# Splitting the per-token expert row gathers into two half-groups with their own semaphores, and interleaving the extra-token slots with the own-token slots

A Trainium2 kernel in raw Bass, reviewed for correctness before it was run.

## The reference

~~~python
import math
import jax
import jax.numpy as jnp
from jax import lax
import numpy as np
D_MODEL = 1024
BATCH = 1
SEQ = 512
DEPTH = 1
ATTN_HEADS = 8
HEAD_DIM = 64
ATTN_WIDTH = ATTN_HEADS * HEAD_DIM
MOBA_BLOCK = 256
MOBA_TOPK = 3
MOBA_QCHUNK = 128
REL_BUCKETS = 32
REL_MAX_DISTANCE = 2048
GMLP_WIDTH = D_MODEL // 2
GMLP_GROUPS = 8
GMLP_GROUP_DIM = GMLP_WIDTH // GMLP_GROUPS
GMLP_CHUNK = 128
PEER_HEADS = 8
PEER_NKEYS = 128
PEER_EXPERTS = PEER_NKEYS * PEER_NKEYS
PEER_QDIM = 128
PEER_HALF = PEER_QDIM // 2
PEER_TOPK = 16
PEER_TOKCHUNK = 128
IN_WIDTH = 3 * ATTN_WIDTH + 2 * GMLP_WIDTH + 2 * D_MODEL
NORM_EPS = 1e-6
NEG_INF = -1e30
kernel_name = "hybrid_moba_gmlp_peer_block"
def rms_norm(x, g):
    xf = x.astype(jnp.float32)
    y = xf * lax.rsqrt(jnp.mean(xf * xf, axis=-1, keepdims=True) + NORM_EPS)
    return (y * g.astype(jnp.float32)).astype(x.dtype)
def layer_norm(x, g, b):
    xf = x.astype(jnp.float32)
    mu = jnp.mean(xf, axis=-1, keepdims=True)
    xc = xf - mu
    var = jnp.mean(xc * xc, axis=-1, keepdims=True)
    y = xc * lax.rsqrt(var + NORM_EPS) * g.astype(jnp.float32) + b.astype(jnp.float32)
    return y.astype(x.dtype)
def t5_bucket(rel):
    max_exact = REL_BUCKETS // 2
    n = jnp.maximum(rel, 0)
    nf = jnp.maximum(n, max_exact).astype(jnp.float32)
    large = max_exact + (jnp.log(nf / max_exact) / math.log(REL_MAX_DISTANCE / max_exact)
                         * (REL_BUCKETS - max_exact)).astype(jnp.int32)
    large = jnp.minimum(large, REL_BUCKETS - 1)
    return jnp.where(n < max_exact, n, large)
def moba_attention(q, k, v, rel_bias):
    B, S, H, dh = q.shape
    nb = -(-S // MOBA_BLOCK)
    pad = nb * MOBA_BLOCK - S
    q = q.transpose(0, 2, 1, 3)
    k = jnp.pad(k.transpose(0, 2, 1, 3), ((0, 0), (0, 0), (0, pad), (0, 0)))
    v = jnp.pad(v.transpose(0, 2, 1, 3), ((0, 0), (0, 0), (0, pad), (0, 0)))
    kb = k.reshape(B, H, nb, MOBA_BLOCK, dh)
    vb = v.reshape(B, H, nb, MOBA_BLOCK, dh)
    scale = dh ** -0.5
    q_blk = jnp.arange(S) // MOBA_BLOCK
    n_slots = min(MOBA_TOPK, nb - 1)
    if n_slots > 0:
        k_mean = jnp.mean(kb.astype(jnp.float32), axis=3)
        score = jnp.einsum('bhsd,bhnd->bhsn', q.astype(jnp.float32), k_mean)
        fully_past = jnp.arange(nb)[None, :] < q_blk[:, None]
        score = jnp.where(fully_past, score, NEG_INF)
        _, sel = lax.top_k(score, n_slots)
    else:
        sel = jnp.zeros((B, H, S, 0), jnp.int32)
    sel_valid = jnp.arange(n_slots)[None, :] < q_blk[:, None]
    nc = S // MOBA_QCHUNK
    q_c = q.reshape(B, H, nc, MOBA_QCHUNK, dh).transpose(2, 0, 1, 3, 4)
    sel_c = sel.reshape(B, H, nc, MOBA_QCHUNK, n_slots).transpose(2, 0, 1, 3, 4)
    valid_c = sel_valid.reshape(nc, MOBA_QCHUNK, n_slots)
    rb = rel_bias.T.astype(jnp.float32)
    b_ix = jnp.arange(B)[:, None, None]
    h_ix = jnp.arange(H)[None, :, None]
    offs = jnp.arange(MOBA_BLOCK)
    def one_chunk(args):
        qc, selc, validc, ci = args
        q_pos = ci * MOBA_QCHUNK + jnp.arange(MOBA_QCHUNK)
        own = (ci * MOBA_QCHUNK) // MOBA_BLOCK
        k_own = lax.dynamic_index_in_dim(kb, own, axis=2, keepdims=False)
        v_own = lax.dynamic_index_in_dim(vb, own, axis=2, keepdims=False)
        rel = q_pos[:, None] - (own * MOBA_BLOCK + offs)[None, :]
        lg = (jnp.einsum('bhqd,bhkd->bhqk', qc, k_own).astype(jnp.float32) * scale
              + rb[:, t5_bucket(rel)])
        logits = [jnp.where(rel >= 0, lg, NEG_INF)]
        for j in range(n_slots):
            idx = selc[..., j]
            k_j = kb[b_ix, h_ix, idx]
            rel_j = q_pos[:, None] - (idx[..., None] * MOBA_BLOCK + offs)
            lg = (jnp.einsum('bhqd,bhqkd->bhqk', qc, k_j).astype(jnp.float32) * scale
                  + rb[h_ix[..., None], t5_bucket(rel_j)])
            logits.append(jnp.where(validc[:, j][:, None], lg, NEG_INF))
        p = jax.nn.softmax(jnp.concatenate(logits, axis=-1), axis=-1).astype(vb.dtype)
        out = jnp.einsum('bhqk,bhkd->bhqd', p[..., :MOBA_BLOCK], v_own)
        for j in range(n_slots):
            v_j = vb[b_ix, h_ix, selc[..., j]]
            out = out + jnp.einsum('bhqk,bhqkd->bhqd',
                                   p[..., (j + 1) * MOBA_BLOCK:(j + 2) * MOBA_BLOCK], v_j)
        return out
    out = lax.map(one_chunk, (q_c, sel_c, valid_c, jnp.arange(nc)))
    return out.transpose(1, 0, 3, 2, 4).reshape(B, S, H * dh)
def spatial_gating(z_u, z_v, ln_g, ln_b, w_s, b_s):
    B, S, _ = z_u.shape
    u = jax.nn.gelu(z_u)
    v = layer_norm(jax.nn.gelu(z_v), ln_g, ln_b)
    nch = S // GMLP_CHUNK
    vc = v.reshape(B, nch, GMLP_CHUNK, GMLP_GROUPS, GMLP_GROUP_DIM)
    causal = jnp.tril(jnp.ones((GMLP_CHUNK, GMLP_CHUNK), dtype=bool))
    w = jnp.where(causal, w_s, jnp.zeros((), w_s.dtype)).astype(v.dtype)
    mixed = jnp.einsum('gts,bnsgc->bntgc', w, vc) + b_s.T[:, :, None].astype(v.dtype)
    return u * mixed.reshape(B, S, GMLP_WIDTH)
def token_mixing(h, w_in, gmlp_ln_g, gmlp_ln_b, gmlp_w_s, gmlp_b_s, rel_bias,
                 w_branch_attn, w_branch_gmlp, w_out):
    B, S, _ = h.shape
    proj = h @ w_in
    a3 = 3 * ATTN_WIDTH
    cuts = [ATTN_WIDTH, 2 * ATTN_WIDTH, a3, a3 + GMLP_WIDTH, a3 + 2 * GMLP_WIDTH,
            a3 + 2 * GMLP_WIDTH + D_MODEL]
    q, k, v, z_u, z_v, g_attn, g_gmlp = jnp.split(proj, cuts, axis=-1)
    heads = (B, S, ATTN_HEADS, HEAD_DIM)
    y_attn = moba_attention(q.reshape(heads), k.reshape(heads), v.reshape(heads), rel_bias)
    y_gmlp = spatial_gating(z_u, z_v, gmlp_ln_g, gmlp_ln_b, gmlp_w_s, gmlp_b_s)
    merged = (jax.nn.sigmoid(g_attn) * (y_attn @ w_branch_attn)
              + jax.nn.sigmoid(g_gmlp) * (y_gmlp @ w_branch_gmlp))
    return merged @ w_out
def peer_ffn(h, w_query, sub_keys, expert_u, expert_v):
    B, S, D = h.shape
    T = B * S
    x = h.reshape(T, D)
    q = (x @ w_query).reshape(T, PEER_HEADS, 2, PEER_HALF).astype(jnp.float32)
    sk = sub_keys.astype(jnp.float32)
    s1 = jnp.einsum('thd,kd->thk', q[:, :, 0], sk[0])
    s2 = jnp.einsum('thd,kd->thk', q[:, :, 1], sk[1])
    v1, i1 = lax.top_k(s1, PEER_TOPK)
    v2, i2 = lax.top_k(s2, PEER_TOPK)
    cand = (v1[..., :, None] + v2[..., None, :]).reshape(T, PEER_HEADS, PEER_TOPK * PEER_TOPK)
    sc, flat = lax.top_k(cand, PEER_TOPK)
    e = (jnp.take_along_axis(i1, flat // PEER_TOPK, axis=-1) * PEER_NKEYS
         + jnp.take_along_axis(i2, flat % PEER_TOPK, axis=-1))
    g = jax.nn.softmax(sc, axis=-1).astype(h.dtype)
    nchunk = T // PEER_TOKCHUNK
    def one_chunk(args):
        xc, ec, gc = args
        u = expert_u[ec]
        a = jax.nn.gelu(jnp.einsum('cd,chkd->chk', xc, u))
        return jnp.einsum('chk,chkd->cd', gc * a, expert_v[ec])
    out = lax.map(one_chunk, (x.reshape(nchunk, PEER_TOKCHUNK, D),
                              e.reshape(nchunk, PEER_TOKCHUNK, PEER_HEADS, PEER_TOPK),
                              g.reshape(nchunk, PEER_TOKCHUNK, PEER_HEADS, PEER_TOPK)))
    return out.reshape(B, S, D)
def setup_inputs(seed: int = 0) -> dict:
    key = jax.random.key(seed)
    ks = jax.random.split(key, 24)
    f32 = jnp.float32
    L = DEPTH
    def nrm(k, shape, scale):
        return jax.random.normal(k, shape, f32) * scale
    return {
        "x": nrm(ks[0], (BATCH, SEQ, D_MODEL), 1.0),
        "c": nrm(ks[1], (BATCH, D_MODEL), 1.0),
        "ada_w": nrm(ks[2], (L, D_MODEL, 6 * D_MODEL), 0.5 * D_MODEL ** -0.5),
        "ada_b": nrm(ks[3], (L, 6 * D_MODEL), 0.02),
        "pre_g1": 1.0 + nrm(ks[4], (L, D_MODEL), 0.02),
        "post_g1": 1.0 + nrm(ks[5], (L, D_MODEL), 0.02),
        "w_in": nrm(ks[6], (L, D_MODEL, IN_WIDTH), D_MODEL ** -0.5),
        "gmlp_ln_g": 1.0 + nrm(ks[7], (L, GMLP_WIDTH), 0.02),
        "gmlp_ln_b": nrm(ks[8], (L, GMLP_WIDTH), 0.02),
        "gmlp_w_s": nrm(ks[9], (L, GMLP_GROUPS, GMLP_CHUNK, GMLP_CHUNK), GMLP_CHUNK ** -0.5),
        "gmlp_b_s": 1.0 + nrm(ks[10], (L, GMLP_GROUPS, GMLP_CHUNK), 0.02),
        "rel_bias": nrm(ks[11], (REL_BUCKETS, ATTN_HEADS), 0.5),
        "w_branch_attn": nrm(ks[12], (L, ATTN_WIDTH, D_MODEL), ATTN_WIDTH ** -0.5),
        "w_branch_gmlp": nrm(ks[13], (L, GMLP_WIDTH, D_MODEL), GMLP_WIDTH ** -0.5),
        "w_out": nrm(ks[14], (L, D_MODEL, D_MODEL), D_MODEL ** -0.5),
        "pre_g2": 1.0 + nrm(ks[15], (L, D_MODEL), 0.02),
        "post_g2": 1.0 + nrm(ks[16], (L, D_MODEL), 0.02),
        "peer_w_query": nrm(ks[17], (L, D_MODEL, PEER_HEADS * PEER_QDIM), D_MODEL ** -0.5),
        "peer_sub_keys": nrm(ks[18], (L, 2, PEER_NKEYS, PEER_HALF), PEER_HALF ** -0.5),
        "peer_u": nrm(ks[19], (L, PEER_EXPERTS, D_MODEL), D_MODEL ** -0.5),
        "peer_v": nrm(ks[20], (L, PEER_EXPERTS, D_MODEL), D_MODEL ** -0.5),
    }
def reference(x, c, ada_w, ada_b, pre_g1, post_g1, w_in, gmlp_ln_g, gmlp_ln_b,
              gmlp_w_s, gmlp_b_s, rel_bias, w_branch_attn, w_branch_gmlp, w_out,
              pre_g2, post_g2, peer_w_query, peer_sub_keys, peer_u, peer_v):
    cond = jax.nn.silu(c)
    for l in range(DEPTH):
        mod = cond @ ada_w[l] + ada_b[l]
        sh1, sc1, gt1, sh2, sc2, gt2 = jnp.split(mod[:, None, :], 6, axis=-1)
        h = rms_norm(x, pre_g1[l]) * (1.0 + sc1) + sh1
        y = token_mixing(h, w_in[l], gmlp_ln_g[l], gmlp_ln_b[l], gmlp_w_s[l], gmlp_b_s[l],
                         rel_bias, w_branch_attn[l], w_branch_gmlp[l], w_out[l])
        x = x + gt1 * rms_norm(y, post_g1[l])
        h = rms_norm(x, pre_g2[l]) * (1.0 + sc2) + sh2
        y = peer_ffn(h, peer_w_query[l], peer_sub_keys[l], peer_u[l], peer_v[l])
        x = x + gt2 * rms_norm(y, post_g2[l])
    return x
_drawn_inputs = setup_inputs
def setup_inputs(seed=0):
    import zlib
    import numpy as np
    out = dict(_drawn_inputs(seed))
    spreads = {}
    factors = {'gmlp_ln_g': 3.466, 'gmlp_ln_b': 3.648, 'gmlp_b_s': 2.87, 'post_g2': 8.0}
    for name, (base, spread) in spreads.items():
        noise = np.random.default_rng([zlib.crc32(name.encode()), seed]).standard_normal(out[name].shape)
        drawn = base * np.exp(spread * noise) if base else spread * noise
        out[name] = jnp.asarray(drawn.astype(out[name].dtype))
    for name, factor in factors.items():
        out[name] = (out[name] * factor).astype(out[name].dtype)
    return out
~~~

## The kernel before

This version passed the check below.

Parts that the change does not touch are left out, as marked.

~~~python
from contextlib import ExitStack
import math
import numpy as np
import concourse.bass as bass
from concourse import mybir
P = 128
D = 1024
S = 512
NT = S // P
KD = D // P
HALF = 512
H, DH = 8, 64
AW = H * DH
GW = D // 2
G, GD = 8, 64
BUCKETS, MAX_DIST = 32, 2048
PH, NK, QD = 8, 128, 128
TOPK = 16
EPS = 1e-6
NEG = -1e30
LOWEST = -3.0e38
F32 = mybir.dt.float32
F32R = mybir.dt.float32r
U32 = mybir.dt.uint32
ALU = mybir.AluOpType
ACT = mybir.ActivationFunctionType
AX = mybir.AxisListType.X
N_ADA, N_IN = 6 * D // HALF, (3 * AW + 2 * GW + 2 * D) // HALF
ADA_FIRST = 4
BLOCKS = [("in", b) for b in range(N_IN)] + [(kind, b) for kind in ("branch", "out") for b in range(2)]
BLOCK_NO = {block: n + ADA_FIRST - 1 for n, block in enumerate(BLOCKS)}
BLOCK_NO |= {("ada", b): b for b in range(ADA_FIRST - 1)}
RING = 3
GRP, XGRP = 4, 2
ORDER = (0, 4, 1, 5, 2, 3)
ROWS = GRP + XGRP
DT = NT - 1
EX = P // 2
DS = DT * P - EX
STEP = 4
N_STEP = NK // STEP
CORNER = 4
CANDS = CORNER * TOPK + (TOPK - CORNER) * CORNER
EARLY = 20
POOL_ROWS = 2
SLICES = [(0, 8), (8, 48), (48, 96), (96, NK)]
# ... lines 47 to 55 left out
GATE_BLK = 5
# ... lines 57 to 65 left out
def gates_before(h):
    at = 4 + 2 * h if h < 4 else 8 + h
    return gate_jobs(at, at + 1)
def gates_behind(h):
    return gate_jobs(5 + 2 * h, 6 + 2 * h) if h < 4 else []
JOBS = {}
# ... lines 72 to 91 left out
NORMS = [(0, t) for t in range(NT)] + [(1, 0), (1, 1), (2, 0), (2, 1), (1, 2), (1, 3), (2, 2), (2, 3)]
NORM_NO = {norm: n + 1 for n, norm in enumerate(NORMS)}
def build(nc, x, c, ada_w, ada_b, rows_g, w_in, ln_gb, w_s, b_s, rel, w_branch, w_out, w_query, keys,
  u_exp, u_by_key, v_exp, hot, ident_in, anti_in, out):
    bias_dram = nc.dram_tensor("bias_scratch", [H, 2 * S], F32, kind="Internal").ap()
    ctx = ExitStack()
    with ctx:
        def sb(name, shape, dt=F32):
            return ctx.enter_context(nc.sbuf_tensor(name, shape, dt))
        def sem(name):
            return ctx.enter_context(nc.semaphore(name))
# ... lines 103 to 222 left out
        banks = [ctx.enter_context(nc.psum_tensor(f"bank{i}", [P, HALF], F32)) for i in range(8)]
# ... lines 224 to 240 left out
        def group(kind):
            return [j for j in JOBS if j[0] == kind]
        x_in = [sem(f"x_in{t}") for t in range(NT)]
        c_in, ada_b_in, gains_in, ident_landed, ln_in, ws_in, bs_in = (
            sem(n) for n in ("c_in", "ada_b_in", "gains_in", "ident_landed", "ln_in", "ws_in", "bs_in"))
        ada_b2_in, gain1_in = sem("ada_b2_in"), sem("gain1_in")
        ada_in = [sem(f"ada_in{r}") for r in range(2)]
        hot_in, rel_in, rel_mask, bias_out, bias_in, keys_in = (
            sem(n) for n in ("hot_in", "rel_in", "rel_mask", "bias_out", "bias_in", "keys_in"))
        blk_in = [sem(f"blk_in{r}") for r in range(RING)]
        cond_exp, cond_ready, sq_ready, rstd_ready, pool_const, pool_chain, dve_chain = (
            sem(n) for n in ("cond_exp", "cond_ready", "sq_ready", "rstd_ready", "pool_const", "pool_chain",
                             "dve_chain"))
        h_ready, v_var, v_rs, v_normed, ws_masked, yg_ready, max_ready, exp_ready, p_ready = (
            sem(n) for n in ("h_ready", "v_var", "v_rs", "v_normed", "ws_masked", "yg_ready", "max_ready",
                             "exp_ready", "p_ready"))
        merged, x_new, h2_ready, idx_ready = (sem(n) for n in ("merged", "x_new", "h2_ready", "idx_ready"))
        wq_in, expd_ready, h2_hi_done, h2_lo_done, picks_ready, hot1_act, hot2_pool, hots_dve, apart_done = (
            sem(n) for n in ("wq_in", "expd_ready", "h2_hi_done", "h2_lo_done", "picks_ready", "hot1_act",
                             "hot2_pool", "hots_dve", "apart_done"))
        w_full, w_staged, picks_copied = sem("w_full"), sem("w_staged"), sem("picks_copied")
        picked, merge_read, own_gelu_done = (
            sem(n) for n in ("picked", "merge_read", "own_gelu_done"))
        w_stored = [sem(f"w_stored{i}") for i in range(2)]
        w_slice = [sem(f"w_slice{i}") for i in range(len(SLICES))]
        u_raw_in, v_raw_in, w_row_in = ([sem(f"{n}{q}") for q in range(STEP)]
                                        for n in ("u_raw_in", "v_raw_in", "w_row_in"))
        u_hi_done, u_lo_done, v_hi_done, v_lo_done, a_full, gel_done, gated_done, g_hi_done, g_lo_done, v_done = (
            sem(n) for n in ("u_hi_done", "u_lo_done", "v_hi_done", "v_lo_done", "a_full", "gel_done",
                             "gated_done", "g_hi_done", "g_lo_done", "v_done"))
        y_full, y_squared, y_normed = sem("y_full"), sem("y_squared"), sem("y_normed")
        h2x_out, h2x_in, ex_ready, ex_in, ex_placed = (
            sem(n) for n in ("h2x_out", "h2x_in", "ex_ready", "ex_in", "ex_placed"))
        fold_ready, parts_copied, folded = sem("fold_ready"), sem("parts_copied"), sem("folded")
        idx_u_set, idx_v_set, u_rows_in, v_rows_in, u_rows_used, v_rows_used, coef_tick, acc_tick = (
            sem(n) for n in ("idx_u_set", "idx_v_set", "u_rows_in", "v_rows_in", "u_rows_used", "v_rows_used",
                             "coef_tick", "acc_tick"))
        chunks_summed, mods_ready = sem("chunks_summed"), sem("mods_ready")
        out_ready, out_stored = sem("out_ready"), sem("out_stored")
        dve_tick, pool_passed, scores_read = sem("dve_tick"), sem("pool_passed"), sem("scores_read")
        w_dram = nc.dram_tensor("w_scratch", [P, NK, DS], F32, kind="Internal").ap()
        h2x_dram = nc.dram_tensor("h2x_scratch", [EX, D], F32, kind="Internal").ap()
        DS_GROUPS = P // 4
        ALL_GROUPS = DS // 4
        v_rows_by = v_exp.rearrange("(i b) d -> b i d", b=NK)
        def turn(j, q):
            return j // STEP + 1
        class Blocks:
            def __init__(self, array, axis):
                self.array, self.axis = array, axis
            def __getitem__(self, b):
                at_b = slice(b, b + 1) if isinstance(b, int) else bass.ds(b, 1)
                if self.axis == 0:
                    return self.array[at_b].rearrange("o p n -> (o p) n")
                return self.array[:, at_b].rearrange("p o n -> p (o n)")
        u_blocks, v_blocks, w_rows = Blocks(u_by_key, 0), Blocks(v_rows_by, 0), Blocks(w_dram, 1)
        def blk(n):
            return ring[:, n % RING]
        def landed(eng, *block):
            if block[0] == "ada" and block[1] >= ADA_FIRST - 1:
                n = block[1] - (ADA_FIRST - 1)
                eng.wait_ge(ada_in[n % 2], 16 * (n // 2 + 1))
# ... lines 303 to 313 left out
        def _(sp):
# ... lines 315 to 369 left out
            def load_gates(q, b):
                sp.dma_start(w_row[:, q], w_rows[b]).then_inc(w_row_in[q], 16)
            def store_gates(t, lo, hi, signal):
                sp.wait_ge(w_staged, min(DS_GROUPS * (t + 1), ALL_GROUPS))
                n = min(P, DS - t * P)
                sp.dma_start(w_dram[:, lo:hi, t * P:t * P + n], staged[t % 2][:, lo:hi, 0:n]).then_inc(signal, 16)
            sp.wait_ge(h2_ready, NT)
            sp.dma_start(h2x_dram, h2[EX:P, NT - 1]).then_inc(h2x_out, 16)
            sp.wait_ge(h2x_out, 16)
            sp.wait_ge(scores_read, NT)
            for half in range(2):
                sp.dma_start(h2x[half * EX:(half + 1) * EX], h2x_dram).then_inc(h2x_in, 16)
            sp.wait_ge(picks_ready, NT)
            sp.wait_ge(ex_ready, 1)
            for half in range(2):
                rows, cut = slice(half * EX, (half + 1) * EX), slice(half * EX, (half + 1) * EX)
                sp.dma_start(ex_picks[rows, 0], starts[EX:P, cut]).then_inc(ex_in, 16)
                sp.dma_start(ex_picks[rows, 1], picks[NT - 1][EX:P, 2, cut]).then_inc(ex_in, 16)
            store_gates(0, 0, NK, w_stored[0])
            store_gates(1, 0, NK, w_stored[1])
# ... lines 390 to 413 left out
            sp.wait_ge(out_ready, 1)
            sp.dma_start(out[0, 0:P, :], acc0).then_inc(out_stored, 16)
            for t in range(DT):
                for f in range(2):
# ... lines 418 to 422 left out
        def _(pool):
# ... lines 424 to 428 left out
            def norm(k, t):
                pool.wait_ge(sq_ready, NORM_NO[k, t])
                link(pool.tensor_scalar(ms(k, t), sumsq(k, t), 1.0 / D, EPS, ALU.mult, ALU.add))
                pool.tensor_tensor(rstd(k, t), ms(k, t), mhalf, ALU.pow).then_inc(rstd_ready, 1)
            pool.memset(rel_sb, NEG).then_inc(rel_mask, 1)
# ... lines 434 to 439 left out
            pool.wait_ge(bias_out, 16)
            pool.dma_start(flipped, bass.AP(bias_dram.tensor, 0, [[1, P], [2 * S, H], [1, S]]))\
                .then_inc(bias_in, 16)
            pool.dma_start(ln_row, ln_gb.partition_broadcast(P)).then_inc(ln_in, 16)
# ... lines 444 to 448 left out
            for t in range(NT):
                pool.wait_ge(v_var, t + 1)
                link(pool.tensor_scalar(v_ms(t), mv(t)[:, 1:2], 1.0, EPS, ALU.mult, ALU.add))
                pool.tensor_tensor(v_rstd(t), v_ms(t), mhalf, ALU.pow).then_inc(v_rs, 1)
            multiplied(pool, *group("ba"))
            pool.dma_start(skb, keys).then_inc(keys_in, 16)
            for k, t in NORMS[NT:3 * NT]:
                norm(k, t)
            pool.memset(one, 1.0).then_inc(pool_const, 1)
            link(pool.iota(lane_i, pattern=[[1, P]], base=0, channel_multiplier=0))
            pool.tensor_copy(lane, lane_i).then_inc(pool_const, 1)
            def gather(table, rows, ix, signal):
                for s in range(ROWS):
                    pool.indirect_dma_start(out=rows[:, s], out_offset=None, in_=table,
                                            in_offset=bass.IndirectOffsetOnAxis(ap=ix[:, s:s + 1], axis=0))\
                        .then_inc(signal, 16)
            def group_of(n):
                at_n = slice(n, n + 1) if isinstance(n, int) else bass.ds(n, 1)
                return idx_by[:, at_n].rearrange("p o s -> p (o s)")
            def gate_rows(n, g, r, token, some):
                slots = 2 if len(some) == 4 else 4
                if not isinstance(g, int) or g >= 2:
                    pool.wait_ge(w_full, g - (slots - 1))
                    pool.nop().then_inc(pool_passed, 1)
                if not isinstance(n, int) or n:
                    pool.wait_ge(hot2_pool, n)
                    pool.nop().then_inc(pool_passed, 1)
                four = slice(token, token + 4) if isinstance(token, int) else bass.ds(token, 4)
                pool.tensor_copy(four_picks, picksT[:, 1:3, four]).then_inc(picks_copied, 1)
                pool.wait_ge(picks_copied, n + 1)
                pool.nop().then_inc(pool_passed, 1)
                for j in some:
                    ins = pool.tensor_scalar(hot2[r][:, j], lane, four_picks[:, 0, j:j + 1], four_picks[:, 1, j:j + 1],
# ... lines 482 to 489 left out
                    gate_rows(m * 2 + r, m * 2 + r, r, m * 8 + 4 * r, range(4))
            stored(pool, ("kT", 2), ("kT", 3))
            pool.wait_ge(hot1_act, EARLY)
            with pool.Fori(EARLY // 4, ALL_GROUPS // 4) as m:
                for e in range(2):
                    gate_rows(m * 2 + (EARLY // 2 + e), m * 4 + (2 * e + 1), 2 * e + 1, m * 16 + (8 * e + 4),
                              range(4 - POOL_ROWS, 4))
            multiplied(pool, *group("h2T"))
            pool.wait_ge(idx_ready, 1)
            pool.tensor_copy(idx_u, group_of(0)).then_inc(idx_u_set, 1)
            pool.wait_ge(idx_u_set, 1)
            pool.wait_ge(w_slice[0], 16)
            pool.wait_ge(w_slice[1], 16)
            gather(u_exp, u_rows, idx_u, u_rows_in)
            pool.tensor_copy(idx_v, group_of(0)).then_inc(idx_v_set, 1)
            pool.wait_ge(idx_v_set, 1)
            pool.wait_ge(w_slice[2], 16)
            gather(v_exp, v_rows, idx_v, v_rows_in)
            def next_rows(n):
                pool.wait_ge(u_rows_used, n + 1)
                pool.nop().then_inc(pool_passed, 1)
                pool.tensor_copy(idx_u, group_of(n + 1)).then_inc(idx_u_set, 1)
                pool.wait_ge(idx_u_set, n + 2)
                pool.nop().then_inc(pool_passed, 1)
                gather(u_exp, u_rows, idx_u, u_rows_in)
                pool.wait_ge(v_rows_used, n + 1)
                pool.nop().then_inc(pool_passed, 1)
                pool.tensor_copy(idx_v, group_of(n + 1)).then_inc(idx_v_set, 1)
                pool.wait_ge(idx_v_set, n + 2)
                pool.nop().then_inc(pool_passed, 1)
                gather(v_exp, v_rows, idx_v, v_rows_in)
            with pool.Fori(0, N_STEP - 1) as n:
                next_rows(n)
            pool.wait_ge(y_squared, 1)
            link(pool.tensor_scalar(y_sq[:, 2 * DT:2 * DT + 1], y_sq[:, 2 * DT:2 * DT + 1], 1.0, D * EPS,
                                    ALU.mult, ALU.add))
            pool.tensor_tensor(y_rstd[:, DT:DT + 1], y_sq[:, 2 * DT:2 * DT + 1], mhalf, ALU.pow).then_inc(y_normed, 1)
            for t in range(DT):
                pool.wait_ge(y_squared, 2 * t + 3)
                a, b = (y_sq[:, 2 * t + f:2 * t + f + 1] for f in range(2))
                link(pool.tensor_scalar(a, a, b, D * EPS, ALU.add, ALU.add))
                pool.tensor_tensor(y_rstd[:, t:t + 1], a, mhalf, ALU.pow).then_inc(y_normed, 1)
        @block.tensor
        def _(pe):
# ... lines 534 to 539 left out
            def arrived(*block):
                return landed(pe, *block)
            def product(job, pairs):
                o = start(*job)
                for k, (a, b) in enumerate(pairs):
                    last = pe.matmul(o[:, :], a, b, start=(k == 0), stop=(k == len(pairs) - 1))
                full(last, *job)
            def transposes(job, blocks):
                o = start(*job)
                for k, a in enumerate(blocks):
                    last = pe.transpose(o[:, k * P:(k + 1) * P], a, ident[:, :])
                full(last, *job)
# ... lines 552 to 669 left out
            stored(pe, *[j for j in JOBS if JOBS[j] >= JOBS["kT", 1] - 7 and j not in (("kT", 2), ("kT", 3))])
            def spread(g, place, share):
                r = place % 2
                if share is None:
# ... lines 674 to 710 left out
            def second(j, r):
# ... lines 712 to 715 left out
                for f in range(2):
                    o, half = banks[2 * (DT - 1) + f][:, :], slice(f * HALF, (f + 1) * HALF)
                    pe.matmul(o, both, v_hi[:, r, half], start=is_first, stop=False)
                    last = pe.matmul(o, both, v_lo[:, r, half], start=False, stop=is_last)
                if is_last:
                    last.then_inc(y_full, 1)
                for t in range(DT - 1):
                    hi, lo = (g_both[:, r, t * P:(t + 1) * P, a] for a in range(2))
                    for f in range(2):
                        o, half = banks[2 * t + f][:, :], slice(f * HALF, (f + 1) * HALF)
                        pe.matmul(o, hi, v_hi[:, r, half], start=is_first, stop=False)
                        pe.matmul(o, hi, v_lo[:, r, half], start=False, stop=False)
                        last = pe.matmul(o, lo, v_hi[:, r, half], start=False, stop=is_last)
                    if is_last:
                        last.then_inc(y_full, 1)
                if not is_last:
                    last.then_inc(v_done, 1)
            pe.wait_ge(w_staged, ALL_GROUPS)
            pe.wait_ge(h2_lo_done, 1)
            first(0, 0)
            for q in range(STEP):
                first(q + 1, (q + 1) % 2)
                second(q, q % 2)
            with pe.Fori(1, N_STEP - 1) as n:
                for q in range(STEP):
                    first(n * STEP + (q + 1), (q + 1) % 2)
                    second(n * STEP + q, q % 2)
            for b in range(NK - STEP, NK):
                if b + 1 < NK:
                    first(b + 1, (b + 1) % 2)
                second(b, b % 2)
            pe.wait_ge(fold_ready, 1)
            pe.wait_ge(gel_done, NK)
            pe.wait_ge(v_rows_used, N_STEP)
            for f in range(2):
                half = slice(f * HALF, (f + 1) * HALF)
                pe.matmul(banks[6 + f][EX:P, :], fold[:, 1], acc_x[:, half], start=True, stop=True)
                pe.wait_ge(parts_copied, f + 1)
                pe.matmul(banks[6 + f][0:EX, :], fold[:, 0], y_parts[:, half], start=True, stop=True).then_inc(folded, 1)
        @block.scalar
        def _(act):
            def quads(a, t, f):
                return a[:, 4 * f:4 * f + 4, t * P:(t + 1) * P]
# ... lines 759 to 939 left out
            def u_high(j, q):
                r = q % 2
                act.wait_ge(u_raw_in[q], 16 * turn(j, q))
                if not isinstance(j, int) or j >= 2:
                    act.wait_ge(a_full, j - 1)
                act.activation(u_hi[:, r], u_raw[:, q], ACT.Copy).then_inc(u_hi_done, 1)
            def v_high(j, q):
                r = q % 2
                act.wait_ge(v_raw_in[q], 16 * turn(j, q))
                if not isinstance(j, int) or j >= 2:
                    act.wait_ge(v_done, j - 1)
                act.activation(v_hi[:, r], v_raw[:, q], ACT.Copy).then_inc(v_hi_done, 1)
            def block_step(b, q):
                r = q % 2
                act.wait_ge(a_full, b + 1)
                if not isinstance(b, int) or b >= 2:
                    act.wait_ge(gated_done, b - 1)
                act.activation(gel[:, r], banks[6 + r][:, 0:DS], ACT.Gelu_apprx_tanh).then_inc(gel_done, 1)
                if not isinstance(b, int) or b + 2 < NK:
                    u_high(b + 2, (q + 2) % STEP)
                act.wait_ge(gated_done, b + 1)
                if not isinstance(b, int) or b >= 2:
                    act.wait_ge(v_done, b - 1)
                act.activation(g_both[:, r, :, 0], gated[:, r], ACT.Copy).then_inc(g_hi_done, 1)
                if not isinstance(b, int) or b + 1 < NK:
                    v_high(b + 1, (q + 1) % STEP)
            def own_gelu(n):
                act.wait_ge(u_rows_used, n + 1)
                act.activation(dots_gelu, dots, ACT.Gelu_apprx_tanh).then_inc(own_gelu_done, 1)
            u_high(0, 0)
            u_high(1, 1)
            v_high(0, 0)
            for q in range(STEP):
                block_step(q, q)
            own_gelu(0)
            with act.Fori(1, N_STEP - 1) as n:
                for q in range(STEP):
                    block_step(n * STEP + q, q)
                    if q == 1:
                        own_gelu(n)
            for q in range(STEP):
                block_step(NK - STEP + q, q)
                if q == 1:
                    own_gelu(N_STEP - 1)
            act.wait_ge(v_rows_used, N_STEP)
            act.wait_ge(sq_ready, sq[0])
            act.activation(junk3, acc0, ACT.Square, accum_out=y_sq[:, 2 * DT:2 * DT + 1]).then_inc(y_squared, 1)
            act.wait_ge(y_full, 1)
            for f in range(2):
                act.activation(y_parts[:, f * HALF:(f + 1) * HALF], banks[2 * (DT - 1) + f][:, :], ACT.Copy)\
                    .then_inc(parts_copied, 1)
            for t in range(DT):
                if t < DT - 1:
                    act.wait_ge(y_full, t + 2)
# ... lines 994 to 1000 left out
        def _(dve):
# ... lines 1002 to 1006 left out
            dve.wait_ge(cond_exp, 1)
            link(dve.tensor_scalar(scol, ecol, 1.0, None, ALU.add))
            link(dve.reciprocal(scol, scol))
            link(dve.tensor_tensor(scol, scol, ccol, ALU.mult))
# ... lines 1011 to 1013 left out
            def plus_bias(b):
                o = take(dve, "ada", b)
                half = mod(b // 2)[:, (b % 2) * HALF:(b % 2 + 1) * HALF]
                dve.tensor_tensor(half, o[:, :], half, ALU.add).then_inc(free("ada", b), 1)
            def with_gain(row, gain, one, by=ALU.add):
                link(dve.scalar_tensor_tensor(mod(row), mod(row), one, gain, by, ALU.mult))
            for b in range(ADA_FIRST):
# ... lines 1021 to 1025 left out
            for t in range(NT):
                dve.wait_ge(rstd_ready, t + 1)
                link(dve.scalar_tensor_tensor(nat[:, t, :], xr[:, t, :], rstd(0, t), mod(1),
                                              ALU.mult, ALU.mult))
                dve.tensor_tensor(nat[:, t, :], nat[:, t, :], mod(0), ALU.add).then_inc(h_ready, 1)
            def chunks(b):
                w, s = landed(dve, "ada", b), sums[:, b % 2]
# ... lines 1033 to 1053 left out
            with_gain(5, gains[:, 2], math.sqrt(D), ALU.mult)
            dve.nop().then_inc(mods_ready, 1)
            for t in range(NT):
                stored(dve, ("in", 4, t))
# ... lines 1058 to 1061 left out
            for t in range(NT):
                dve.wait_ge(v_rs, t + 1)
                link(dve.tensor_scalar(zv[:, t, :], zv[:, t, :], mv(t)[:, 0:1], v_rstd(t), ALU.subtract, ALU.mult))
                link(dve.tensor_tensor(zv[:, t, :], zv[:, t, :], ln_row[:, 0, :], ALU.mult))
                dve.tensor_tensor(zv[:, t, :], zv[:, t, :], ln_row[:, 1, :], ALU.add).then_inc(v_normed, 1)
            dve.wait_ge(v_normed, NT)
            dve.wait_ge(bs_in, 16)
            stored(dve, *[("in", 3, t) for t in range(NT)])
            for q in range(4):
# ... lines 1071 to 1077 left out
                dve.wait_ge(yg_ready, 2 * q + 2)
                dve.nop().then_inc(free("mix", q), 1)
            def biased(h):
                if h >= 2:
                    multiplied(dve, *[("pT", h - 2, i) for i in range(NT)])
                for i in range(NT):
                    o = take(dve, "s", h, i)
                    w = P * (i + 1)
                    link(dve.tensor_tensor_reduce(out=prob(h, i), in0=o[:, 0:w], in1=bias[:, h, S - w:S], scale=1.0,
                                                  scalar=LOWEST, op0=ALU.add, op1=ALU.max, accum_out=mx(h, i)))
                    dve.nop().then_inc(free("s", h, i), 1)
                    dve.tensor_scalar(nmx(h, i), mx(h, i), -1.0, None, ALU.mult).then_inc(max_ready, 1)
            def normed(h):
# ... lines 1091 to 1101 left out
            for t in range(NT):
                for f in range(2):
# ... lines 1104 to 1110 left out
                    stored(dve, ("ba", t, f), ("bg", t, f))
                    dve.tensor_tensor(ga[:, t, cut], ga[:, t, cut], gg[:, t, cut], ALU.add).then_inc(merged, 1)
            dve.nop().then_inc(merge_read, 1)
            def x_step(t):
                dve.wait_ge(rstd_ready, NORM_NO[1, t])
                dve.wait_ge(x_in[t], 32)
                link(dve.scalar_tensor_tensor(nat[:, t, :], nat[:, t, :], rstd(1, t), mod(2), ALU.mult, ALU.mult))
                dve.tensor_tensor(xr[:, t, :], xr[:, t, :], nat[:, t, :], ALU.add).then_inc(x_new, 1)
            def h2_step(t):
                rows = h2_0 if t == 0 else h2[:, t]
                dve.wait_ge(rstd_ready, NORM_NO[2, t])
                link(dve.scalar_tensor_tensor(rows, xr[:, t, :], rstd(2, t), mod(4), ALU.mult, ALU.mult))
                dve.tensor_tensor(rows, rows, mod(3), ALU.add).then_inc(h2_ready, 1)
            ticks = [0]
            def tick(ins):
                ticks[0] += 1
                ins.then_inc(dve_tick, 1)
            def settled():
                dve.wait_ge(dve_tick, ticks[0])
            def pick(t):
# ... lines 1131 to 1158 left out
                settled()
                dve.nop().then_inc(scores_read, 1)
                dve.tensor_copy(top_f, top_i)
                for h in range(PH):
# ... lines 1163 to 1181 left out
                settled()
                dve.nop().then_inc(picked, 1)
                for n, by in ((1, 4), (2, 2)):
                    ins = dve.tensor_single_scalar(place[:, n], place[:, 0], by, ALU.logical_shift_right)
# ... lines 1186 to 1215 left out
            def divide(t):
# ... lines 1217 to 1219 left out
                settled()
                tick(dve.reciprocal(einv, esum))
                settled()
                dve.tensor_tensor(picks[t][:, 2, :].rearrange("p (h k) -> p h k", h=PH), heads,
# ... lines 1224 to 1229 left out
            dve.wait_ge(h2_ready, 2)
            tick(dve.tensor_copy(iota_f, iota_i))
            pick(0)
            divide(0)
# ... lines 1234 to 1242 left out
            dve.tensor_tensor(h2_lo, h2T[:, :, P:P + DS], h2_hi.bitcast(F32), ALU.subtract).then_inc(h2_lo_done, 1)
            divide(3)
            link(dve.memset(acc0, 0.0))
            dve.wait_ge(picks_ready, NT)
            tick(dve.scalar_tensor_tensor(starts.bitcast(U32), picks[NT - 1][:, 0, :], float(NK), picks[NT - 1][:, 1, :],
                                          ALU.mult, ALU.add))
            settled()
            dve.nop().then_inc(ex_ready, 1)
            by_four = [a.rearrange("p (n s) -> p n s", s=GRP) for a in (picks[0][:, 0], picks[0][:, 1], picks[0][:, 2])]
            tick(dve.scalar_tensor_tensor(idx_by[:, :, 0:GRP], by_four[0], float(NK), by_four[1], ALU.mult, ALU.add))
            settled()
            dve.tensor_copy(gate_by[:, :, 0:GRP], by_four[2]).then_inc(ex_placed, 1)
            stored(dve, ("kT", 2), ("kT", 3))
            dve.wait_ge(pool_const, 2)
            with dve.Fori(EARLY // 4, ALL_GROUPS // 4) as m:
                for r in range(4):
                    dve.wait_ge(w_full, m * 4 + (r - 3))
                    dve.tensor_tensor(hot1[r], lane.unsqueeze(1).to_broadcast([P, 4, P]),
                                      picksT[:, 0, bass.ds(m * 16 + 4 * r, 4)].unsqueeze(2).to_broadcast([P, 4, P]),
                                      ALU.is_equal)
                    for j in range(4 if r % 2 == 0 else 4 - POOL_ROWS):
                        token = bass.ds(m * 16 + (4 * r + j), 1)
                        ins = dve.tensor_scalar(hot2[r][:, j], lane, picksT[:, 1, token], picksT[:, 2, token],
                                                ALU.is_equal, ALU.mult)
                    ins.then_inc(hots_dve, 1)
            dve.wait_ge(ex_in, 64)
            by_two = [ex_picks[:, a].rearrange("p (n s) -> p n s", s=XGRP) for a in range(2)]
            dve.tensor_copy(gate_by[:, :, GRP:ROWS], by_two[1]).then_inc(ex_placed, 1)
            dve.tensor_copy(idx_by[:, :, GRP:ROWS], by_two[0].bitcast(U32)).then_inc(idx_ready, 1)
            def u_low(j, q):
                r = q % 2
                dve.wait_ge(u_hi_done, j + 1)
                dve.tensor_tensor(u_lo[:, r], u_raw[:, q], u_hi[:, r].bitcast(F32), ALU.subtract)\
                    .then_inc(u_lo_done, 1)
            def v_low(j, q):
                r = q % 2
                dve.wait_ge(v_hi_done, j + 1)
                dve.tensor_tensor(v_lo[:, r], v_raw[:, q], v_hi[:, r].bitcast(F32), ALU.subtract)\
                    .then_inc(v_lo_done, 1)
            def block_step(b, q):
# ... lines 1283 to 1285 left out
                dve.tensor_tensor(gated[:, r], gel[:, r], w_row[:, q], ALU.mult).then_inc(gated_done, 1)
                if not isinstance(b, int) or b + 2 < NK:
                    u_low(b + 2, (q + 2) % STEP)
                dve.wait_ge(g_hi_done, b + 1)
                dve.tensor_tensor(g_both[:, r, :, 1], gated[:, r], g_both[:, r, :, 0].bitcast(F32), ALU.subtract)\
                    .then_inc(g_lo_done, 1)
            def next_values(b, q):
                if not isinstance(b, int) or b + 1 < NK:
                    v_low(b + 1, (q + 1) % STEP)
            def own(n, q):
                if q == 0:
                    dve.wait_ge(u_rows_in, n * (16 * ROWS) + 16 * ROWS)
                if q < 2:
                    for s in range(3 * q, 3 * q + 3):
                        ins = dve.scalar_tensor_tensor(u_rows[:, s], u_rows[:, s], 1.0, h2_0 if s < GRP else h2x,
                                                       ALU.mult, ALU.mult, accum_out=dots[:, s:s + 1])
                    if q == 1:
                        ins.then_inc(u_rows_used, 1)
                    return
                if q == 2:
                    dve.wait_ge(own_gelu_done, n + 1)
                    dve.wait_ge(v_rows_in, n * (16 * ROWS) + 16 * ROWS)
                    if not isinstance(n, int) or n:
                        dve.wait_ge(v_rows_used, n)
                    at_n = slice(n, n + 1) if isinstance(n, int) else bass.ds(n, 1)
                    dve.tensor_tensor(coef, dots_gelu, gate_by[:, at_n].rearrange("p o s -> p (o s)"), ALU.mult)\
                        .then_inc(coef_tick, 1)
                    dve.wait_ge(coef_tick, n + 1)
                each = ROWS - 1
                for place, s in enumerate(ORDER):
                    if place // 3 != q - 2:
                        continue
                    before = [p for p in range(place) if (ORDER[p] < GRP) == (s < GRP)]
                    if before:
                        dve.wait_ge(acc_tick, n * each + (before[-1] + 1))
                    elif s >= GRP:
                        if not isinstance(n, int) or n:
                            dve.wait_ge(acc_tick, n * each + (max(p for p in range(ROWS) if ORDER[p] >= GRP) + 1 - each))
                        else:
                            dve.wait_ge(ex_placed, 3)
                    into = acc0 if s < GRP else acc_x
                    ins = dve.scalar_tensor_tensor(into, v_rows[:, s], coef[:, s:s + 1], into, ALU.mult, ALU.add)
                    ins.then_inc(acc_tick if place < each else v_rows_used, 1)
            u_low(0, 0)
            u_low(1, 1)
            v_low(0, 0)
            for q in range(STEP):
                block_step(q, q)
                next_values(q, q)
            dve.wait_ge(h2x_in, 32)
            dve.wait_ge(ex_placed, 2)
            dve.memset(acc_x, 0.0).then_inc(ex_placed, 1)
            dve.wait_ge(w_slice[len(SLICES) - 1], 16)
            two = ident.rearrange("p (t a) -> p t a", a=2)
            dve.tensor_tensor(fold[:, 0], two[:, :, 0], two[:, :, 1], ALU.add)
            dve.tensor_tensor(fold[:, 1], ident[:, 0:EX], ident[:, EX:P], ALU.add).then_inc(fold_ready, 1)
            for q in range(STEP):
                own(0, q)
            with dve.Fori(1, N_STEP - 1) as n:
                for q in range(STEP):
                    block_step(n * STEP + q, q)
                    own(n, q)
                    next_values(n * STEP + q, q)
            for q in range(STEP):
                block_step(NK - STEP + q, q)
                own(N_STEP - 1, q)
                next_values(NK - STEP + q, q)
            dve.wait_ge(v_rows_used, N_STEP)
            dve.wait_ge(y_normed, 1)
            r = y_rstd[:, DT:DT + 1]
            link(dve.scalar_tensor_tensor(acc0, acc0, r, gate2, ALU.mult, ALU.mult))
            dve.tensor_tensor(acc0, xr[:, 0, :], acc0, ALU.add).then_inc(out_ready, 1)
            for t in range(DT):
                r = y_rstd[:, t:t + 1]
                dve.wait_ge(y_normed, t + 2)
                for f in range(2):
                    half = slice(f * HALF, (f + 1) * HALF)
                    link(dve.scalar_tensor_tensor(y_out[:, t, half], y_bank(t, f), r, gate2[:, half],
                                                  ALU.mult, ALU.mult))
                    dve.tensor_tensor(y_out[:, t, half], xr[:, t + 1, half], y_out[:, t, half], ALU.add)\
                        .then_inc(out_ready, 1)
def kernel(x, c, ada_w, ada_b, pre_g1, post_g1, w_in, gmlp_ln_g, gmlp_ln_b, gmlp_w_s, gmlp_b_s, rel_bias,
# ... lines 1368 to 1371 left out
    half = QD // 2
    keys = np.zeros((QD, 2 * NK), np.float32)
    for side in range(2):
        keys[side * half:(side + 1) * half, side * NK:(side + 1) * NK] = a(peer_sub_keys)[0, side].T
    arrays = {
        "x": a(x), "c": a(c)[0].reshape(KD, P).T, "ada_w": a(ada_w)[0], "ada_b": a(ada_b)[0],
# ... lines 1378 to 1380 left out
        "w_branch": np.concatenate([a(w_branch_attn)[0], a(w_branch_gmlp)[0]]), "w_out": a(w_out)[0],
        "w_query": a(peer_w_query)[0], "keys": keys, "u_exp": a(peer_u)[0],
        "u_by_key": a(peer_u)[0].reshape(NK, NK, KD, P).transpose(1, 3, 2, 0).reshape(NK, P, KD * NK),
        "v_exp": a(peer_v)[0],
        "hot": bucket_onehot(), "ident_in": np.eye(P, dtype=np.float32),
        "anti_in": np.eye(P, dtype=np.float32)[::-1],
# ... lines 1387 to 1389 left out
    args = [nc.dram_tensor(k, list(v.shape), F32, kind="ExternalInput").ap() for k, v in arrays.items()]
    out = nc.dram_tensor("out", [1, S, D], F32, kind="ExternalOutput").ap()
# ... lines 1392 to 1394 left out
~~~

## The change

The six gathered rows of each step are handled as two parts of three slots, each with its own index, landed and used semaphores. GpSimd can then refill one part while VectorE still works on the other, instead of waiting for the whole group of six. The extra-token slots move from 4 and 5 to 1 and 3, so the two accumulator chains alternate and each half holds work for both kinds of token at most where it helps. Arithmetic and summation order per accumulator are meant to stay the same.

~~~diff
--- before.py
+++ after.py
@@ -31,9 +31,10 @@
 BLOCK_NO = {block: n + ADA_FIRST - 1 for n, block in enumerate(BLOCKS)}
 BLOCK_NO |= {("ada", b): b for b in range(ADA_FIRST - 1)}
 RING = 3
 GRP, XGRP = 4, 2
-ORDER = (0, 4, 1, 5, 2, 3)
+EXTRA = (1, 3)
+PART = 3
 ROWS = GRP + XGRP
 DT = NT - 1
 EX = P // 2
 DS = DT * P - EX
@@ -271,11 +272,12 @@
         y_full, y_squared, y_normed = sem("y_full"), sem("y_squared"), sem("y_normed")
         h2x_out, h2x_in, ex_ready, ex_in, ex_placed = (
             sem(n) for n in ("h2x_out", "h2x_in", "ex_ready", "ex_in", "ex_placed"))
         fold_ready, parts_copied, folded = sem("fold_ready"), sem("parts_copied"), sem("folded")
-        idx_u_set, idx_v_set, u_rows_in, v_rows_in, u_rows_used, v_rows_used, coef_tick, acc_tick = (
-            sem(n) for n in ("idx_u_set", "idx_v_set", "u_rows_in", "v_rows_in", "u_rows_used", "v_rows_used",
-                             "coef_tick", "acc_tick"))
+        idx_u_set, idx_v_set, u_rows_in, v_rows_in, u_rows_used, v_rows_used = (
+            [sem(f"{n}{part}") for part in range(ROWS // PART)]
+            for n in ("idx_u_set", "idx_v_set", "u_rows_in", "v_rows_in", "u_rows_used", "v_rows_used"))
+        coef_tick, acc_tick = sem("coef_tick"), sem("acc_tick")
         chunks_summed, mods_ready = sem("chunks_summed"), sem("mods_ready")
         out_ready, out_stored = sem("out_ready"), sem("out_stored")
         dve_tick, pool_passed, scores_read = sem("dve_tick"), sem("pool_passed"), sem("scores_read")
         w_dram = nc.dram_tensor("w_scratch", [P, NK, DS], F32, kind="Internal").ap()
@@ -456,16 +458,22 @@
                 norm(k, t)
             pool.memset(one, 1.0).then_inc(pool_const, 1)
             link(pool.iota(lane_i, pattern=[[1, P]], base=0, channel_multiplier=0))
             pool.tensor_copy(lane, lane_i).then_inc(pool_const, 1)
-            def gather(table, rows, ix, signal):
-                for s in range(ROWS):
+            def gather(n, part, table, rows, ix, ix_set, landed):
+                slots = slice(part * PART, (part + 1) * PART)
+                at_n = slice(n, n + 1) if isinstance(n, int) else bass.ds(n, 1)
+                pool.tensor_copy(ix[:, slots], idx_by[:, at_n, slots].rearrange("p o s -> p (o s)")).then_inc(ix_set[part], 1)
+                pool.wait_ge(ix_set[part], n + 1)
+                pool.nop().then_inc(pool_passed, 1)
+                for s in range(part * PART, (part + 1) * PART):
                     pool.indirect_dma_start(out=rows[:, s], out_offset=None, in_=table,
                                             in_offset=bass.IndirectOffsetOnAxis(ap=ix[:, s:s + 1], axis=0))\
-                        .then_inc(signal, 16)
-            def group_of(n):
-                at_n = slice(n, n + 1) if isinstance(n, int) else bass.ds(n, 1)
-                return idx_by[:, at_n].rearrange("p o s -> p (o s)")
+                        .then_inc(landed[part], 16)
+            def gather_u(n, part):
+                gather(n, part, u_exp, u_rows, idx_u, idx_u_set, u_rows_in)
+            def gather_v(n, part):
+                gather(n, part, v_exp, v_rows, idx_v, idx_v_set, v_rows_in)
             def gate_rows(n, g, r, token, some):
                 slots = 2 if len(some) == 4 else 4
                 if not isinstance(g, int) or g >= 2:
                     pool.wait_ge(w_full, g - (slots - 1))
@@ -495,30 +503,24 @@
                     gate_rows(m * 2 + (EARLY // 2 + e), m * 4 + (2 * e + 1), 2 * e + 1, m * 16 + (8 * e + 4),
                               range(4 - POOL_ROWS, 4))
             multiplied(pool, *group("h2T"))
             pool.wait_ge(idx_ready, 1)
-            pool.tensor_copy(idx_u, group_of(0)).then_inc(idx_u_set, 1)
-            pool.wait_ge(idx_u_set, 1)
             pool.wait_ge(w_slice[0], 16)
             pool.wait_ge(w_slice[1], 16)
-            gather(u_exp, u_rows, idx_u, u_rows_in)
-            pool.tensor_copy(idx_v, group_of(0)).then_inc(idx_v_set, 1)
-            pool.wait_ge(idx_v_set, 1)
+            for part in range(2):
+                gather_u(0, part)
             pool.wait_ge(w_slice[2], 16)
-            gather(v_exp, v_rows, idx_v, v_rows_in)
+            for part in range(2):
+                gather_v(0, part)
             def next_rows(n):
-                pool.wait_ge(u_rows_used, n + 1)
-                pool.nop().then_inc(pool_passed, 1)
-                pool.tensor_copy(idx_u, group_of(n + 1)).then_inc(idx_u_set, 1)
-                pool.wait_ge(idx_u_set, n + 2)
-                pool.nop().then_inc(pool_passed, 1)
-                gather(u_exp, u_rows, idx_u, u_rows_in)
-                pool.wait_ge(v_rows_used, n + 1)
-                pool.nop().then_inc(pool_passed, 1)
-                pool.tensor_copy(idx_v, group_of(n + 1)).then_inc(idx_v_set, 1)
-                pool.wait_ge(idx_v_set, n + 2)
-                pool.nop().then_inc(pool_passed, 1)
-                gather(v_exp, v_rows, idx_v, v_rows_in)
+                for part in range(2):
+                    pool.wait_ge(u_rows_used[part], n + 1)
+                    pool.nop().then_inc(pool_passed, 1)
+                    gather_u(n + 1, part)
+                for part in range(2):
+                    pool.wait_ge(v_rows_used[part], n + 1)
+                    pool.nop().then_inc(pool_passed, 1)
+                    gather_v(n + 1, part)
             with pool.Fori(0, N_STEP - 1) as n:
                 next_rows(n)
             pool.wait_ge(y_squared, 1)
             link(pool.tensor_scalar(y_sq[:, 2 * DT:2 * DT + 1], y_sq[:, 2 * DT:2 * DT + 1], 1.0, D * EPS,
@@ -745,9 +747,9 @@
                     first(b + 1, (b + 1) % 2)
                 second(b, b % 2)
             pe.wait_ge(fold_ready, 1)
             pe.wait_ge(gel_done, NK)
-            pe.wait_ge(v_rows_used, N_STEP)
+            pe.wait_ge(v_rows_used[1], N_STEP)
             for f in range(2):
                 half = slice(f * HALF, (f + 1) * HALF)
                 pe.matmul(banks[6 + f][EX:P, :], fold[:, 1], acc_x[:, half], start=True, stop=True)
                 pe.wait_ge(parts_copied, f + 1)
@@ -963,9 +965,9 @@
                 act.activation(g_both[:, r, :, 0], gated[:, r], ACT.Copy).then_inc(g_hi_done, 1)
                 if not isinstance(b, int) or b + 1 < NK:
                     v_high(b + 1, (q + 1) % STEP)
             def own_gelu(n):
-                act.wait_ge(u_rows_used, n + 1)
+                act.wait_ge(u_rows_used[1], n + 1)
                 act.activation(dots_gelu, dots, ACT.Gelu_apprx_tanh).then_inc(own_gelu_done, 1)
             u_high(0, 0)
             u_high(1, 1)
             v_high(0, 0)
@@ -980,9 +982,9 @@
             for q in range(STEP):
                 block_step(NK - STEP + q, q)
                 if q == 1:
                     own_gelu(N_STEP - 1)
-            act.wait_ge(v_rows_used, N_STEP)
+            act.wait_ge(v_rows_used[1], N_STEP)
             act.wait_ge(sq_ready, sq[0])
             act.activation(junk3, acc0, ACT.Square, accum_out=y_sq[:, 2 * DT:2 * DT + 1]).then_inc(y_squared, 1)
             act.wait_ge(y_full, 1)
             for f in range(2):
@@ -1248,11 +1250,17 @@
                                           ALU.mult, ALU.add))
             settled()
             dve.nop().then_inc(ex_ready, 1)
             by_four = [a.rearrange("p (n s) -> p n s", s=GRP) for a in (picks[0][:, 0], picks[0][:, 1], picks[0][:, 2])]
-            tick(dve.scalar_tensor_tensor(idx_by[:, :, 0:GRP], by_four[0], float(NK), by_four[1], ALU.mult, ALU.add))
+            mine = (slice(0, 3, 2), slice(0, 2)), (slice(4, 6), slice(2, 4))
+            for to, of in mine:
+                ins = dve.scalar_tensor_tensor(idx_by[:, :, to], by_four[0][:, :, of], float(NK), by_four[1][:, :, of],
+                                               ALU.mult, ALU.add)
+            tick(ins)
             settled()
-            dve.tensor_copy(gate_by[:, :, 0:GRP], by_four[2]).then_inc(ex_placed, 1)
+            for to, of in mine:
+                ins = dve.tensor_copy(gate_by[:, :, to], by_four[2][:, :, of])
+            ins.then_inc(ex_placed, 1)
             stored(dve, ("kT", 2), ("kT", 3))
             dve.wait_ge(pool_const, 2)
             with dve.Fori(EARLY // 4, ALL_GROUPS // 4) as m:
                 for r in range(4):
@@ -1266,10 +1274,10 @@
                                                 ALU.is_equal, ALU.mult)
                     ins.then_inc(hots_dve, 1)
             dve.wait_ge(ex_in, 64)
             by_two = [ex_picks[:, a].rearrange("p (n s) -> p n s", s=XGRP) for a in range(2)]
-            dve.tensor_copy(gate_by[:, :, GRP:ROWS], by_two[1]).then_inc(ex_placed, 1)
-            dve.tensor_copy(idx_by[:, :, GRP:ROWS], by_two[0].bitcast(U32)).then_inc(idx_ready, 1)
+            dve.tensor_copy(gate_by[:, :, 1:4:2], by_two[1]).then_inc(ex_placed, 1)
+            dve.tensor_copy(idx_by[:, :, 1:4:2], by_two[0].bitcast(U32)).then_inc(idx_ready, 1)
             def u_low(j, q):
                 r = q % 2
                 dve.wait_ge(u_hi_done, j + 1)
                 dve.tensor_tensor(u_lo[:, r], u_raw[:, q], u_hi[:, r].bitcast(F32), ALU.subtract)\
@@ -1292,41 +1300,44 @@
             def next_values(b, q):
                 if not isinstance(b, int) or b + 1 < NK:
                     v_low(b + 1, (q + 1) % STEP)
             def own(n, q):
-                if q == 0:
-                    dve.wait_ge(u_rows_in, n * (16 * ROWS) + 16 * ROWS)
+                part = q % 2
+                slots = range(part * PART, (part + 1) * PART)
+                rows_in = 16 * PART
                 if q < 2:
-                    for s in range(3 * q, 3 * q + 3):
-                        ins = dve.scalar_tensor_tensor(u_rows[:, s], u_rows[:, s], 1.0, h2_0 if s < GRP else h2x,
+                    dve.wait_ge(u_rows_in[part], n * rows_in + rows_in)
+                    for s in slots:
+                        ins = dve.scalar_tensor_tensor(u_rows[:, s], u_rows[:, s], 1.0, h2x if s in EXTRA else h2_0,
                                                        ALU.mult, ALU.mult, accum_out=dots[:, s:s + 1])
-                    if q == 1:
-                        ins.then_inc(u_rows_used, 1)
+                    ins.then_inc(u_rows_used[part], 1)
                     return
+                after_first = not isinstance(n, int) or n > 0
                 if q == 2:
                     dve.wait_ge(own_gelu_done, n + 1)
-                    dve.wait_ge(v_rows_in, n * (16 * ROWS) + 16 * ROWS)
-                    if not isinstance(n, int) or n:
-                        dve.wait_ge(v_rows_used, n)
+                    if after_first:
+                        dve.wait_ge(v_rows_used[1], n)
                     at_n = slice(n, n + 1) if isinstance(n, int) else bass.ds(n, 1)
                     dve.tensor_tensor(coef, dots_gelu, gate_by[:, at_n].rearrange("p o s -> p (o s)"), ALU.mult)\
                         .then_inc(coef_tick, 1)
                     dve.wait_ge(coef_tick, n + 1)
-                each = ROWS - 1
-                for place, s in enumerate(ORDER):
-                    if place // 3 != q - 2:
-                        continue
-                    before = [p for p in range(place) if (ORDER[p] < GRP) == (s < GRP)]
-                    if before:
-                        dve.wait_ge(acc_tick, n * each + (before[-1] + 1))
-                    elif s >= GRP:
-                        if not isinstance(n, int) or n:
-                            dve.wait_ge(acc_tick, n * each + (max(p for p in range(ROWS) if ORDER[p] >= GRP) + 1 - each))
-                        else:
-                            dve.wait_ge(ex_placed, 3)
-                    into = acc0 if s < GRP else acc_x
+                dve.wait_ge(v_rows_in[part], n * rows_in + rows_in)
+                for s in slots:
+                    into = acc_x if s in EXTRA else acc0
+                    if s == 1 and after_first:
+                        dve.wait_ge(acc_tick, n * 4 - 1)
+                    elif s == 1:
+                        dve.wait_ge(ex_placed, 3)
+                    elif s == 2:
+                        dve.wait_ge(acc_tick, n * 4 + 1)
+                    elif s == 3:
+                        dve.wait_ge(acc_tick, n * 4 + 2)
+                    elif s == 4:
+                        dve.wait_ge(v_rows_used[0], n + 1)
+                    elif s == 5:
+                        dve.wait_ge(acc_tick, n * 4 + 4)
                     ins = dve.scalar_tensor_tensor(into, v_rows[:, s], coef[:, s:s + 1], into, ALU.mult, ALU.add)
-                    ins.then_inc(acc_tick if place < each else v_rows_used, 1)
+                    ins.then_inc(v_rows_used[part] if s % PART == PART - 1 else acc_tick, 1)
             u_low(0, 0)
             u_low(1, 1)
             v_low(0, 0)
             for q in range(STEP):
@@ -1349,9 +1360,9 @@
             for q in range(STEP):
                 block_step(NK - STEP + q, q)
                 own(N_STEP - 1, q)
                 next_values(NK - STEP + q, q)
-            dve.wait_ge(v_rows_used, N_STEP)
+            dve.wait_ge(v_rows_used[1], N_STEP)
             dve.wait_ge(y_normed, 1)
             r = y_rstd[:, DT:DT + 1]
             link(dve.scalar_tensor_tensor(acc0, acc0, r, gate2, ALU.mult, ALU.mult))
             dve.tensor_tensor(acc0, xr[:, 0, :], acc0, ALU.add).then_inc(out_ready, 1)
~~~

## The check

The check is the build for the chip, then a run in the instruction-level simulator with its race detector on. The run must end, and the outputs must be finite and agree with the reference within bounds. The ways it can end:

A. it passes
B. a data race: two accesses to the same memory (SBUF, PSUM or DRAM) that nothing orders, a PSUM bank conflict among them
C. a semaphore race: a wait that different increments can meet, or an increment or clear that is not ordered with a wait and can change what the wait sees
D. deadlock or hang: instructions wait on each other for ever, whether the build finds the cycle, the simulator stops, or the run times out
E. NaN or inf turns up in an output or on the way
F. wrong values: finite, but they differ from the reference by more than the check allows
G. a read of memory that was never written or still holds another tile's data, or an access out of bounds
H. the build refuses the kernel: no space, an operand or instruction that the hardware rules do not allow, or a check of the builder such as low-precision accumulation
I. the chip stops the program with an error

## The review, before the run

**Accumulator chain (most intricate).** `acc_tick` is incremented by slots 0, 1, 3 and 4. Slot 2 increments `v_rows_used[0]` and slot 5 increments `v_rows_used[1]`. In trip n the ticks reach 4n+1, 4n+2, 4n+3 and 4n+4.

- `acc0` takes slots 0, 2, 4, 5.
  - Slot 0 follows the previous slot 5 through `dve.wait_ge(v_rows_used[1], n)`. At n=0 it follows the linked memset.
  - Slot 2 waits for 4n+1, which is slot 0.
  - Slot 4 waits for `v_rows_used[0]` at n+1, which is slot 2.
  - Slot 5 waits for 4n+4, which is slot 4.
- `acc_x` takes slots 1 and 3.
  - Slot 1 waits for 4n-1, which is slot 3 of trip n-1, since 4(n-1)+3 = 4n-1. At n=0 it waits for `ex_placed` 3, the memset.
  - Slot 3 waits for 4n+2, which is slot 1.

At n=31 the values are plain integers and `after_first` holds. Every read-after-write has its wait.

**Landed counts.** Each part adds 3 × 16 = 48 per trip, and the wait is `n * rows_in + rows_in` = 48(n+1). The next gathers of a part start only after its used semaphore reaches n+1. VectorE raises that after its landed wait, so later DMAs cannot satisfy an earlier wait.

**Buffer reuse.**
- `u_rows`, `v_rows`: the part's increment sits on its last slot. VectorE is strict FIFO, and the old code already let one `u_rows_used` increment stand for six instructions.
- `idx_u`, `idx_v`: a part's three columns are rewritten only after its used count, hence after its DMAs landed. The other part's columns are different bytes. `wait_ge(ix_set[part], n + 1)` matches one copy per part per trip; `next_rows` passes n+1.
- `dots`: ACT waits for `u_rows_used[1]`, raised after both halves in program order. VectorE passes `own_gelu_done` n+1 before the next trip's first write.
- `coef`: rewritten only after `v_rows_used[1]` n.
- The initial `w_slice` waits still precede the same gathers.

**Deadlock.** GpSimd waits in the order u0, u1, v0, v1. VectorE produces these at q = 0, 1, 2, 3 and, of the gathers, needs only those issued in the previous pass, or before the loop for trip 0. GpSimd gathers trip 0 and then 31 more, which matches 32 trips of `own`. The ACT call order is unchanged.

**Slot mapping.** Own picks go to `slice(0, 3, 2)` (0, 2) and `slice(4, 6)`, from picks 0:2 and 2:4. Extra picks go to `1:4:2` (1, 3). `idx_by` and `gate_by` use the same map, and `h2x if s in EXTRA else h2_0` agrees with `acc_x if s in EXTRA else acc0`. All six slots are written before `idx_ready`. Slot 1 now reads `h2x` at q=0, but `h2x_in` 32 and `ex_placed` 2 are waited on before `own(0, 0)`.

**Numerics.** `acc0` still sums its four own picks in the old order, and `acc_x` its two. The result should be bit-identical.

**Tail.** PE, ACT and VectorE wait for `v_rows_used[1]` at 32. Slot 5 is the last `acc0` write. The last `acc_x` write, slot 3, comes before it and is covered by slot 5's tick wait.

**Resources.** Six more semaphores on roughly 113 visible ones stay below the 256 on the core that the Trainium skill's overview page gives, of which some are reserved. Loop-dependent wait expressions on VectorE do not grow: 4n-1, 4n+1, 4n+2 and 4n+4 replace five expressions in 5n.

**Least trusted place.** `idx_by[:, at_n, slots].rearrange("p o s -> p (o s)")` merges a size-1 dimension of step 6 with three elements of step 1. The old merge was contiguous (6 = 6 × 1). This one is well defined only because o has size 1, so a strict `rearrange` could refuse it. The stepped slices `0:3:2` and `1:4:2` carry a smaller builder risk. Both are ordinary access patterns once built.

A 87%, B 3%, C 2%, D 1%, E 0.5%, F 1%, G 0.5%, H 4.5%, I 0.5%.

Forecast: A

## The result

The version passed the check. It also gave the right result on a Trainium2 chip.

## Why

The change holds because each per-part semaphore has one kind of increment and each accumulator write still waits for the previous write to the same accumulator. The run shows the whole version clean. No run with a wait removed is shown, so the slips below are derived from the code and were not run.

**Accumulators.** `ins.then_inc(v_rows_used[part] if s % PART == PART - 1 else acc_tick, 1)` sends slots 2 and 5 to `v_rows_used` and slots 0, 1, 3 and 4 to `acc_tick`. In trip n the ticks are therefore 4n+1 to 4n+4.

- `acc0` runs 0, 2, 4, 5. Slot 2 waits for 4n+1. Slot 4 uses `dve.wait_ge(v_rows_used[0], n + 1)`, because slot 2 raises no `acc_tick`. Slot 5 waits for 4n+4.
- Across trips, slot 0 comes after `dve.wait_ge(v_rows_used[1], n)`.
- `acc_x` runs 1, 3. Slot 3 waits for 4n+2. Slot 1 waits for 4n-1, the tick of slot 3 in the trip before.

Keeping the old factor of five would ask for counts that four ticks per trip fall behind: slot 3 would wait for 5n+2 when at most 4n+2 ticks can have come, which is short from trip 1 on, and VectorE would stop. Letting slot 4 wait for 4n+2 would name slot 1, which writes the other accumulator. The Trainium skill's VectorE page says that a dependent read right behind its writer on the same engine is not safe without a semaphore, and that one intervening instruction removed the stale read in its measurement. Slot 3 runs between slots 2 and 4, so whether a chip would show stale data there is not settled; the code gives that step its own wait and does not rest on the spacing.

**Landed rows.** Three gathers of 16 give 48 per part and trip, matching `n * rows_in + rows_in`. Each part has its own semaphore. With one shared semaphore and the same half counts, completions of the other part's DMAs could fill the count while a row is still in flight. The skill's DMA page warns of this for two DMAs that share a semaphore.

**Refill.** GpSimd refills a part after `pool.wait_ge(u_rows_used[part], n + 1)` or the `v_rows_used` form. For `v_rows` part 1, slot 5 has already waited for 4n+4, so slots 3 and 4 are finished. For part 0, slot 2 waits only for slot 0. Slot 1's read is covered by VectorE's in-order queue, as the `u_rows` reads already were in the passing version. Putting the increment on slot 0 or 1 would have released rows still to be read.

**Indices.** `gather` copies only its own three columns and waits with `pool.wait_ge(ix_set[part], n + 1)`. There is one copy per part and trip: trip 0 before the loop, then `next_rows` passes n+1 for 31 passes, giving 32. The columns are rewritten only after the rows fetched with them were used.

**No cycle.** GpSimd takes u0, u1, v0, v1, and VectorE releases them in that order at q = 0, 1, 2, 3. Of the gathers, each release in trip n needs only those issued in the previous pass, or before the loop for trip 0. The release at q = 2 also waits for ACT's `own_gelu_done`, which needs `u_rows_used[1]` from q = 1.

**Mapping.** `mine` and `1:4:2` place own picks in 0, 2, 4, 5 and extra picks in 1, 3, for `idx_by` and `gate_by` alike. The tests `s in EXTRA` choose the input row and the accumulator by the same set. Had only one of the tables kept the old placing, gates would have multiplied the wrong rows with no race at all. Slot 1 now reads `h2x` at q = 0, but `dve.wait_ge(h2x_in, 32)` precedes `own(0, 0)`.

**Builder.** The stepped slices and `idx_by[:, at_n, slots].rearrange("p o s -> p (o s)")` were accepted by the build.

The evidence does not settle which waits are strictly needed, nor whether the split makes the kernel faster.

## On a chip

The DMA engines finish independently and only the full count means the data has landed, and the code waits for 48 per part and trip. The stated correct chip result holds for the inputs and timing of that run, and nothing shown speaks to speed.

## The review in hindsight

The forecast was right. The deciding step was writing out the ticks, "In trip n the ticks reach 4n+1, 4n+2, 4n+3 and 4n+4", and then matching every read of `acc0` and `acc_x` to one of them, to a `v_rows_used` count or, in trip 0, to the memset. That closed the place where two slots leave `acc_tick` for `v_rows_used`, including slot 4's wait on the other semaphore. The count of 48 per part and the order u0, u1, v0, v1 closed the landed waits and the deadlock question.

One step was thinner than it reads. For `u_rows` and `v_rows` together it says "the part's increment sits on its last slot", and cites the old `u_rows_used`. The old `v_rows_used` sat on an instruction that had first waited for all five earlier ticks of its trip. In the new part 0, slot 2 waits only for slot 0, so slot 1's read of `v_rows` now rests on VectorE's order alone. The conclusion stands, but the `v_rows` case was new.

The doubt about `rearrange` over a size-1 dimension was reasonable to keep; the build accepted it.

## What to carry to other kernels

When a buffer group is split into parts, give each part its own landed and used semaphores and recount increments per trip for each one. If some instructions of a chain move their increment to another semaphore, renumber every wait in the chain and check that each names the instruction that last wrote the same accumulator. When slots are permuted, follow the permutation through every table and every test that depends on the slot number.
